# A change to a kernel

A Trainium2 kernel in Tile for eight cores. Each change is traced through the code before it is run; then its result is given, and at the end why.

## The inputs

From the reference program:

~~~python
D_MODEL = 1024
BATCH = 1
SEQ = 512
DEPTH = 1
CONV_DIM = 512
CONV_WIDTH = 3
N_HEADS = 16
N_KV_HEADS = 4
HEAD_DIM = 64
GROUP = N_HEADS // N_KV_HEADS
CMP_LEN = 32
CMP_STRIDE = 16
CMP_HIDDEN = 256
SEL_LEN = 64
SEL_TOP = 16
WINDOW = 512
Q_BLOCK = 64
N_NSA_BRANCHES = 3
D_FF = -(-8 * D_MODEL // (3 * 256)) * 256
EPS = 1e-6
Q_COLS = N_HEADS * HEAD_DIM
KV_COLS = N_KV_HEADS * HEAD_DIM
IN_SIZES = (CONV_DIM, CONV_DIM, CONV_DIM, Q_COLS,
            KV_COLS, KV_COLS, KV_COLS, KV_COLS, KV_COLS, KV_COLS,
            N_NSA_BRANCHES * N_HEADS, D_MODEL, D_MODEL)
IN_COLS = sum(IN_SIZES)
kernel_name = "hybrid_shortconv_nsa_gated_merge"
_drawn_inputs = setup_float32
def setup_float32(seed: int = 0) -> dict:
    key = jax.random.key(0)
    ks = jax.random.split(key, 20)
    L = DEPTH
    nrm = lambda k, shape, fan_in: jax.random.normal(k, shape, jnp.float32) * (fan_in ** -0.5)
    gain = lambda k, shape: 1.0 + 0.05 * jax.random.normal(k, shape, jnp.float32)
    return {
        "x": jax.random.normal(ks[0], (BATCH, SEQ, D_MODEL), jnp.float32),
        "w_in": nrm(ks[1], (L, D_MODEL, IN_COLS), D_MODEL),
        "conv_w": nrm(ks[2], (L, CONV_WIDTH, CONV_DIM), CONV_WIDTH),
        "w_conv_out": nrm(ks[3], (L, CONV_DIM, D_MODEL), CONV_DIM),
        "cmp_pos_k": 0.1 * jax.random.normal(ks[4], (L, CMP_LEN, HEAD_DIM), jnp.float32),
        "cmp_w1_k": nrm(ks[5], (L, CMP_LEN * HEAD_DIM, CMP_HIDDEN), CMP_LEN * HEAD_DIM),
        "cmp_w2_k": nrm(ks[6], (L, CMP_HIDDEN, HEAD_DIM), CMP_HIDDEN),
        "cmp_pos_v": 0.1 * jax.random.normal(ks[7], (L, CMP_LEN, HEAD_DIM), jnp.float32),
        "cmp_w1_v": nrm(ks[8], (L, CMP_LEN * HEAD_DIM, CMP_HIDDEN), CMP_LEN * HEAD_DIM),
        "cmp_w2_v": nrm(ks[9], (L, CMP_HIDDEN, HEAD_DIM), CMP_HIDDEN),
        "w_attn_out": nrm(ks[10], (L, Q_COLS, D_MODEL), Q_COLS),
        "w_o": nrm(ks[11], (L, D_MODEL, D_MODEL), D_MODEL),
        "g_mix": gain(ks[12], (L, D_MODEL)),
        "g_ffn": gain(ks[13], (L, D_MODEL)),
        "w_gate": nrm(ks[14], (L, D_MODEL, D_FF), D_MODEL),
        "w_up": nrm(ks[15], (L, D_MODEL, D_FF), D_MODEL),
        "w_down": nrm(ks[16], (L, D_FF, D_MODEL), D_FF),
        "g_final": gain(ks[17], (D_MODEL,)),
    }
def setup_float32(seed=0):
    import zlib
    import numpy as np
    out = dict(_drawn_inputs(seed))
    spreads = {}
    factors = {'cmp_pos_k': 32.685, 'cmp_pos_v': 3.527}
    for name, (base, spread) in spreads.items():
        noise = np.random.default_rng([zlib.crc32(name.encode()), seed]).standard_normal(out[name].shape)
        drawn = base * np.exp(spread * noise) if base else spread * noise
        out[name] = __import__('jax').numpy.asarray(drawn.astype(out[name].dtype))
    for name, factor in factors.items():
        out[name] = (out[name] * factor).astype(out[name].dtype)
    return out
def setup_inputs():
    return {k: jnp.asarray(v).astype(jnp.bfloat16) for k, v in setup_float32(0).items()}
~~~

## The kernel

This version passes the check below.

~~~python
from concourse import mybir
import concourse.bass as bass
from concourse.masks import make_identity, make_causal_mask
ACT = mybir.ActivationFunctionType
ALU = mybir.AluOpType
AX = mybir.AxisListType
BF = mybir.dt.bfloat16
F32 = mybir.dt.float32
I32 = mybir.dt.int32
ALL8 = ("core_a", "core_b", "hbm")
G8 = [list(range(8))]
EPS = 1e-6
NEG = -1.0e30
def input_shard_spec():
    return {
        "w_gate": (None, None, ALL8),
        "w_up": (None, None, ALL8),
        "w_down": (None, ALL8, None),
    }
def kernel(tc, ins, outs):
    nc = tc.nc
    out = outs[0]
    x = ins["x"]
    win = ins["w_in"]
    PE, DVE, SC, GP, SP = nc.tensor, nc.vector, nc.scalar, nc.gpsimd, nc.sync
    pid = nc.partition_id()
    kvh = pid // 2
    with tc.sbuf_pool(name="cst", bufs=1) as C, tc.sbuf_pool(name="wk", bufs=2) as W, \
            tc.sbuf_pool(name="tiny", bufs=4) as T, \
            tc.psum_pool(name="p2", bufs=2) as P, tc.psum_pool(name="p1", bufs=1) as P1:
        def bank(tag, shape=(128, 512), dt=F32):
            return (P if tag in ("pp", "s", "st") else P1).tile(list(shape), dt, name="b_" + tag, tag=tag)
        xtt = C.tile([128, 4, 1024], BF, name="xtt", tag="xt")
        xt = [xtt[:, t, :] for t in range(4)]
        for t in range(4):
            SP.dma_start(out=xt[t], in_=x[0, 128 * t:128 * (t + 1), :])
        gm = C.tile([8, 128], BF, name="gm")
        gf = C.tile([8, 128], BF, name="gf")
        SP.dma_start(out=gm[:], in_=ins["g_mix"][0, :].rearrange("(k p) -> k p", p=128))
        SP.dma_start(out=gf[:], in_=ins["g_ffn"][0, :].rearrange("(k p) -> k p", p=128))
        def wload(dst, start, n):
            SP.dma_start(out=dst, in_=win[0, :, bass.ds(start, n)].rearrange("(k p) f -> p k f", p=128))
        wq = C.tile([128, 8, 128], BF, name="wq")
        wkk = C.tile([128, 8, 128], BF, name="wkk")
        wvg = C.tile([128, 8, 134], BF, name="wvg")
        wg48 = C.tile([128, 8, 48], BF, name="wg48")
        wcv = C.tile([128, 8, 128], BF, name="wcv")
        wcb = C.tile([128, 8, 128], BF, name="wcb")
        wh = C.tile([128, 8, 64], BF, name="wh")
        wgc = C.tile([128, 8, 128], BF, name="wgc")
        wga = C.tile([128, 8, 128], BF, name="wga")
        wload(wkk[:, :, 0:64], 3072 + kvh * 64, 64)
        wload(wkk[:, :, 64:128], 3584 + kvh * 64, 64)
        wload(wq[:], 1536 + pid * 128, 128)
        wload(wvg[:, :, 0:64], 3328 + kvh * 64, 64)
        wload(wvg[:, :, 64:128], 3840 + kvh * 64, 64)
        wload(wg48[:], 4096, 48)
        wload(wcv[:, :, 0:64], 2560 + kvh * 64, 64)
        wload(wcv[:, :, 64:128], 2816 + kvh * 64, 64)
        wload(wcb[:, :, 0:64], 512 + pid * 64, 64)
        wload(wcb[:, :, 64:128], 0 + pid * 64, 64)
        wload(wh[:], 1024 + pid * 64, 64)
        cw = C.tile([64, 3], BF, name="cw")
        with nc.allow_non_contiguous_dma(reason="192 values"):
            SP.dma_start(out=cw[:], in_=ins["conv_w"][0, :, bass.ds(pid * 64, 64)].rearrange("k c -> c k"))
        wload(wgc[:], 4144 + pid * 128, 128)
        wload(wga[:], 5168 + pid * 128, 128)
        pos = C.tile([32, 128], BF, name="pos")
        SP.dma_start(out=pos[0:16, :], in_=ins["cmp_pos_k"][0].rearrange("(j p) d -> j (p d)", p=2))
        SP.dma_start(out=pos[16:32, :], in_=ins["cmp_pos_v"][0].rearrange("(j p) d -> j (p d)", p=2))
        w1 = [C.tile([128, 16, 256], BF, name=f"w1{n}", tag=f"w1{n}") for n in "kv"]
        w2 = [C.tile([128, 2, 64], BF, name=f"w2{n}") for n in "kv"]
        for i, n in enumerate("kv"):
            SP.dma_start(out=w1[i][:], in_=ins[f"cmp_w1_{n}"][0].rearrange("(j q) f -> q j f", q=128))
            SP.dma_start(out=w2[i][:], in_=ins[f"cmp_w2_{n}"][0].rearrange("(j q) f -> q j f", q=128))
        wco = C.tile([64, 8, 1024], BF, name="wco")
        SP.dma_start(out=wco[:], in_=ins["w_conv_out"][0].rearrange("(r p) f -> p r f", p=64))
        wao = C.tile([128, 8, 1024], BF, name="wao")
        wo = C.tile([128, 8, 1024], BF, name="wo")
        for hf in range(2):
            SP.dma_start(out=wao[:, 4 * hf:4 * hf + 4, :], in_=ins["w_attn_out"][0, 512 * hf:512 * hf + 512, :].rearrange("(r p) f -> p r f", p=128))
        for hf in range(2):
            SP.dma_start(out=wo[:, 4 * hf:4 * hf + 4, :], in_=ins["w_o"][0, 512 * hf:512 * hf + 512, :].rearrange("(r p) f -> p r f", p=128))
        xo = C.tile([128, 512], BF, name="xo")
        xr = x[0].rearrange("(t s a) f -> t s a f", s=8, a=16)
        for hf in range(2):
            for t in range(4):
                SP.dma_start(out=xo[64 * hf + 16 * t:64 * hf + 16 * t + 16, :],
                             in_=xr[t, bass.ds(pid, 1), :, 512 * hf:512 * hf + 512].rearrange("s a f -> (s a) f"))
        wg = C.tile([128, 8, 352], BF, name="wg")
        wu = C.tile([128, 8, 352], BF, name="wu")
        wd = C.tile([128, 3, 1024], BF, name="wd")
        SP.dma_start(out=wg[:], in_=ins["w_gate"][0].rearrange("(k p) f -> p k f", p=128))
        SP.dma_start(out=wu[:], in_=ins["w_up"][0].rearrange("(k p) f -> p k f", p=128))
        SP.dma_start(out=wd[:, 0:2, :], in_=ins["w_down"][0, 0:256, :].rearrange("(k p) f -> p k f", p=128))
        SP.dma_start(out=wd[0:96, 2, :], in_=ins["w_down"][0, 256:352, :])
        gfin = C.tile([128, 512], BF, name="gfin")
        for hf in range(2):
            SP.dma_start(out=gfin[64 * hf:64 * hf + 64, :], in_=ins["g_final"][512 * hf:512 * hf + 512].partition_broadcast(64))
        epst = C.tile([128, 1], F32, name="epst")
        DVE.memset(epst[:], EPS)
        warm = C.tile([128, 1], F32, name="warm")
        SC.activation(warm[:], epst[:], ACT.Sqrt)
        idn = C.tile([128, 128], BF, name="idn")
        make_identity(nc, idn[:])
        cm = C.tile([128, 128], BF, name="cm")
        make_causal_mask(nc, cm[:], mask_val=NEG)
        cmT = C.tile([128, 128], BF, name="cmT")
        GP.memset(cmT[:], 0.0)
        GP.affine_select(out=cmT[:], in_=cmT[:], compare_op=ALU.is_ge, fill=NEG, base=0, pattern=[[1, 128]], channel_multiplier=-1)
        kaug = [C.tile([66, 512], BF, name=f"kaug{b}") for b in range(2)]
        qaug = [C.tile([66, 512], BF, name=f"qaug{h}") for h in range(2)]
        for b in range(2):
            GP.memset(kaug[b][64:66, :], 0.0)
            GP.affine_select(out=kaug[b][64:66, :], in_=kaug[b][64:66, :], compare_op=ALU.not_equal, fill=1.0,
                             base=-b, pattern=[[0, 512]], channel_multiplier=1)
        vaug = C.tile([128, 2, 4, 65], BF, name="vaug")
        GP.memset(vaug[:], 1.0)
        mc = C.tile([128, 4, 32], F32, name="mc")
        GP.memset(mc[:], 0.0)
        GP.affine_select(out=mc[:], in_=mc[:], compare_op=ALU.is_ge, fill=NEG, base=-31, pattern=[[128, 4], [-16, 32]], channel_multiplier=1)
        vcb = C.tile([64, 128], BF, name="vcb")
        GP.memset(vcb[:], 0.0)
        upad = C.tile([64, 514], BF, name="upad")
        GP.memset(upad[:, 0:2], 0.0)
        pairf = C.tile([128, 2, 64], F32, name="pairf")
        GP.memset(pairf[:], 0.0)
        for hh in range(2):
            for h2 in range(2):
                GP.affine_select(out=pairf[:, hh, :], in_=pairf[:, hh, :], compare_op=ALU.not_equal, fill=1.0,
                                 base=-64 * h2, pattern=[[-1, 64]], channel_multiplier=1)
        onesf = C.tile([128, 128], F32, name="onesf")
        GP.memset(onesf[:], 1.0)
        msum = C.tile([128, 4, 64], BF, name="msum")
        GP.memset(msum[:], 0.0)
        for t in range(4):
            for r in range(8):
                GP.affine_select(out=msum[:, t, 16 * t:16 * t + 16], in_=msum[:, t, 16 * t:16 * t + 16], compare_op=ALU.not_equal, fill=1.0,
                                 base=-16 * r, pattern=[[-1, 16]], channel_multiplier=1)
        nT = C.tile([128, 8, 512], BF, name="nT", tag="big0")
        gmT = C.tile([128, 8], F32, name="gmT")
        gfT = C.tile([128, 8], F32, name="gfT")
        posT = C.tile([128, 32], BF, name="posT")
        oT = C.tile([128, 8, 64], BF, name="oT")
        bcv = C.tile([64, 8, 64], BF, name="bcv")
        Gs = C.tile([128, 8, 128], BF, name="Gs")
        oA = C.tile([128, 8, 64], BF, name="oA")
        bA = C.tile([64, 8, 64], BF, name="bA")
        GA = C.tile([128, 8, 128], BF, name="GA")
        perm = lambda ap: ap.rearrange("p (t s a) -> p t s a", t=4, s=8)
        pg = bank("m", (128, 64), BF)
        PE.transpose(pg[:, 0:8], gm[:], idn[0:8, 0:8])
        PE.transpose(pg[:, 8:16], gf[:], idn[0:8, 0:8])
        DVE.tensor_copy(gmT[:], pg[:, 0:8])
        DVE.tensor_copy(gfT[:], pg[:, 8:16])
        for t in range(4):
            ss = T.tile([128, 1], F32, name="ss")
            jk = W.tile([128, 1024], BF, name="jk")
            SC.activation(jk[:], xt[t], ACT.Square, accum_out=ss[:])
            r = T.tile([128, 1], F32, name="r")
            SC.activation(r[:], ss[:], ACT.Sqrt, scale=1.0 / 1024, bias=epst[:])
            DVE.reciprocal(r[:], r[:])
            xn = W.tile([128, 1024], BF, name="xn")
            DVE.tensor_scalar(xn[:], xt[t], r[:], None, op0=ALU.mult)
            pt = bank("pp" if t % 2 else "s", (128, 8, 128), BF)
            for k in range(8):
                PE.transpose(pt[:, k, :], xn[:, 128 * k:128 * k + 128], idn[:])
            DVE.tensor_tensor(nT[:, :, 128 * t:128 * t + 128], pt[:], gmT[:].unsqueeze(2).to_broadcast([128, 8, 128]), op=ALU.mult)
        blk = [C.tile([128, 16, 32], BF, name=f"blk{n}") for n in "kv"]
        gat = C.tile([128, 4, 6], F32, name="gat")
        def proj(w, m):
            ps = bank("pp")
            for k in range(8):
                PE.matmul(ps[0:m, :], lhsT=w[:, k, :], rhs=nT[:, k, :], start=(k == 0), stop=(k == 7))
            return ps
        ps = proj(wkk, 128)
        DVE.tensor_copy(kaug[0][0:64, :], ps[0:64, :])
        SC.copy(kaug[1][0:64, :], ps[64:128, :])
        ps = proj(wq, 128)
        SC.copy(qaug[0][0:64, :], ps[0:64, :])
        DVE.tensor_copy(qaug[1][0:64, :], ps[64:128, :])
        negm = [C.tile([128, 4, 2], BF, name=f"negm{h}") for h in range(2)]
        osum = C.tile([128, 4, 128], F32, name="osum")
        osb = C.tile([128, 4, 128], BF, name="osb")
        def row_max(h):
            mt = T.tile([128, 4, 2], F32, name="mt")
            for t in range(4):
                n = 128 * (t + 1)
                nb = 2 if t < 2 else 1
                for b0 in range(0, 2, nb):
                    s = bank("s", (128, nb, 512 // nb))
                    for bi in range(nb):
                        PE.matmul(s[:, bi, 0:n], lhsT=qaug[h][0:64, n - 128:n], rhs=kaug[b0 + bi][0:64, 0:n], start=True, stop=False)
                        PE.matmul(s[:, bi, n - 128:n], lhsT=idn[:], rhs=cm[:], start=False, stop=True)
                    DVE.tensor_reduce(mt[:, t, b0:b0 + nb], s[:, :, 0:n], axis=AX.X, op=ALU.max)
            DVE.tensor_scalar(negm[h][:], mt[:], -1.0, None, op0=ALU.mult)
            nm = bank("m", (66, 512), BF)
            for t in range(4):
                PE.transpose(nm[64:66, 128 * t:128 * t + 128], negm[h][:, t, :], idn[:])
            SC.copy(qaug[h][64:66, :], nm[64:66, :])
        def branch(h, b, first):
            pts = []
            for j in range(4):
                st = bank("st")
                n = 512 - 128 * j
                PE.matmul(st[:, 0:n], lhsT=kaug[b][:, 128 * j:128 * j + 128], rhs=qaug[h][:, 128 * j:512], start=True, stop=False)
                PE.matmul(st[:, 0:128], lhsT=idn[:], rhs=cmT[:], start=False, stop=True)
                pt = W.tile([128, 512], BF, name=f"pt{j}")
                SC.activation(pt[:, 0:n], st[:, 0:n], ACT.Exp, scale=0.125)
                pts.append(pt)
            o = bank("o", (128, 4, 65))
            for t in range(4):
                for j in range(t + 1):
                    PE.matmul(o[:, t, :], lhsT=pts[j][:, 128 * (t - j):128 * (t - j) + 128], rhs=vaug[:, b, j, :], start=(j == 0), stop=(j == t))
            ir = T.tile([128, 4], F32, name="ir")
            DVE.tensor_scalar(ir[:], o[:, :, 64], 1e-30, None, op0=ALU.max)
            DVE.reciprocal(ir[:], ir[:])
            DVE.tensor_tensor(ir[:], ir[:], gat[:, :, 2 * (b + 1) + h], op=ALU.mult)
            dst = osum[:, :, 64 * h:64 * h + 64]
            if first:
                DVE.tensor_tensor(dst, o[:, :, 0:64], ir[:].unsqueeze(2).to_broadcast([128, 4, 64]), op=ALU.mult)
            else:
                ob = W.tile([128, 4, 64], F32, name="ob")
                DVE.tensor_tensor(ob[:], o[:, :, 0:64], ir[:].unsqueeze(2).to_broadcast([128, 4, 64]), op=ALU.mult)
                DVE.tensor_tensor(dst, dst, ob[:], op=ALU.add)
        row_max(0)
        DVE.tensor_copy(wvg[:, :, 128:134].rearrange("p k (b h) -> p k b h", h=2),
                        wg48[:].rearrange("p k (b h) -> p k b h", h=16)[:, :, :, bass.ds(2 * pid, 2)])
        for t2 in range(2):
            pv = bank("m", (128, 2, 134))
            for t in range(2):
                for k in range(8):
                    tt = 2 * t2 + t
                    PE.matmul(pv[:, t, :], lhsT=nT[:, k, 128 * tt:128 * tt + 128], rhs=wvg[:, k, :], start=(k == 0), stop=(k == 7))
            for b in range(2):
                DVE.tensor_copy(vaug[:, b, 2 * t2:2 * t2 + 2, 0:64], pv[:, :, 64 * b:64 * b + 64])
            SC.activation(gat[:, 2 * t2:2 * t2 + 2, :], pv[:, :, 128:134], ACT.Tanh, scale=0.5)
        DVE.tensor_scalar(gat[:], gat[:], 0.5, 0.5, op0=ALU.mult, op1=ALU.add)
        branch(0, 0, True)
        row_max(1)
        branch(0, 1, False)
        branch(1, 0, True)
        branch(1, 1, False)
        pcb2 = proj(wcb, 128)
        ph = proj(wh, 64)
        hs = C.tile([64, 512], BF, name="hs")
        bs = C.tile([64, 512], BF, name="bs")
        SC.copy(hs[:], ph[0:64, :])
        SC.copy(bs[:], pcb2[64:128, :])
        cwf = C.tile([64, 3], F32, name="cwf")
        DVE.tensor_copy(cwf[:], cw[:])
        DVE.tensor_tensor(upad[:, 2:514], pcb2[0:64, :], hs[:], op=ALU.mult)
        cv = C.tile([64, 512], F32, name="cv")
        DVE.tensor_scalar(cv[:], upad[:, 0:512], cwf[:, 0:1], None, op0=ALU.mult)
        cv2 = C.tile([64, 512], F32, name="cv2")
        DVE.scalar_tensor_tensor(cv2[:], in0=upad[:, 1:513], scalar=cwf[:, 1:2], in1=cv[:], op0=ALU.mult, op1=ALU.add)
        cv3 = C.tile([64, 512], F32, name="cv3")
        DVE.scalar_tensor_tensor(cv3[:], in0=upad[:, 2:514], scalar=cwf[:, 2:3], in1=cv2[:], op0=ALU.mult, op1=ALU.add)
        DVE.tensor_tensor(bcv[:].rearrange("p s (t a) -> p t s a", t=4), perm(cv3[:]), perm(bs[:]), op=ALU.mult)
        for gi, w in enumerate((wgc, wga)):
            ps = proj(w, 128)
            tg = W.tile([128, 512], F32, name="tg")
            SC.activation(tg[:], ps[:], ACT.Tanh, scale=0.5)
            DVE.tensor_scalar(Gs[:, :, 64 * gi:64 * gi + 64].rearrange("p s (t a) -> p t s a", t=4), perm(tg[:]), 0.5, 0.5, op0=ALU.mult, op1=ALU.add)
        with tc.collective(replica_groups=G8, shared_outs=[GA[:], bA[:]], sems=2) as cc:
            s0, s1 = cc.sems
            i0 = cc.remote_dma_broadcast_einops(bA[:], bcv[:], remote_sem=s0, rearrange="R p S f -> S p R f")
            i1 = cc.remote_dma_broadcast_einops(GA[:], Gs[:], remote_sem=s1, rearrange="R p S f -> S p R f")
            cc.wait_inc(s0, i0, acquire=[bA[:]])
            cc.wait_inc(s1, i1, acquire=[GA[:]])
        ps = proj(wcv, 128)
        PE.transpose(pg[:, 32:64], pos[:], idn[0:32, 0:32])
        DVE.tensor_copy(posT[:], pg[:, 32:64])
        for i in range(2):
            src = ps[64 * i:64 * i + 64, :]
            for p in range(2):
                for jj in range(2):
                    ap = src[:, 16 * jj:16 * jj + 496].rearrange("d (n j p) -> d j n p", j=8, p=2)[:, :, :, p]
                    eng = SC.copy if (i + p) % 2 == 0 else DVE.tensor_copy
                    eng(blk[i][64 * p:64 * p + 64, 8 * jj:8 * jj + 8, 0:31], ap)
            DVE.tensor_copy(blk[i][:, :, 31:32], posT[:, 16 * i:16 * i + 16].unsqueeze(2))
        z = C.tile([128, 4, 32], F32, name="z")
        for i in range(2):
            pc = bank("m", (128, 2, 32))
            for hc in range(2):
                for j in range(16):
                    PE.matmul(pc[:, hc, :], lhsT=w1[i][:, j, 128 * hc:128 * hc + 128], rhs=blk[i][:, j, :], start=(j == 0), stop=(j == 15))
            pcb = T.tile([128, 2], F32, name="pcb")
            DVE.tensor_copy(pcb[:], pc[:, :, 31])
            DVE.tensor_tensor(z[:, 2 * i:2 * i + 2, :], pc[:], pcb[:].unsqueeze(2).to_broadcast([128, 2, 32]), op=ALU.add)
        z2 = C.tile([128, 4, 32], F32, name="z2")
        DVE.tensor_tensor(z2[:], z[:], z[:], op=ALU.mult)
        DVE.tensor_scalar(z2[:], z2[:], 0.044715, 1.0, op0=ALU.mult, op1=ALU.add)
        u = C.tile([128, 4, 32], F32, name="u")
        DVE.tensor_tensor(u[:], z2[:], z[:], op=ALU.mult)
        th = C.tile([128, 4, 32], F32, name="th")
        SC.activation(th[:], u[:], ACT.Tanh, scale=0.7978845608028654)
        ge = C.tile([128, 4, 32], BF, name="ge")
        DVE.scalar_tensor_tensor(ge[:], in0=th[:], scalar=1.0, in1=z[:], op0=ALU.add, op1=ALU.mult)
        pk = bank("m", (64, 128))
        for hc in range(2):
            PE.matmul(pk[:, 0:32], lhsT=w2[0][:, hc, :], rhs=ge[:, hc, :], start=(hc == 0), stop=(hc == 1))
        ge2 = C.tile([128, 2, 2, 32], BF, name="ge2")
        for d in range(2):
            DVE.tensor_copy(ge2[:, :, d, :], ge[:, 2:4, :])
        for hc in range(2):
            PE.matmul(pk[:, 64:128], lhsT=ge2[:, hc, :, :].rearrange("p a b -> p (a b)"), rhs=w2[1][:, hc, :], start=(hc == 0), stop=(hc == 1))
        kcm = C.tile([64, 32], BF, name="kcm")
        SC.activation(kcm[:], pk[:, 0:32], ACT.Copy, scale=0.5)
        SC.activation(vcb[0:32, 0:64], pk[0:32, 64:128], ACT.Copy, scale=0.5)
        SC.activation(vcb[32:64, 64:128], pk[32:64, 64:128], ACT.Copy, scale=0.5)
        sc = bank("m", (128, 4, 2, 32))
        for t in range(4):
            for h in range(2):
                PE.matmul(sc[:, t, h, :], lhsT=qaug[h][0:64, 128 * t:128 * t + 128], rhs=kcm[:], start=True, stop=True)
        sm = C.tile([128, 4, 2, 32], F32, name="sm")
        DVE.tensor_tensor(sm[:], sc[:], mc[:].unsqueeze(2).to_broadcast([128, 4, 2, 32]), op=ALU.add)
        mx = C.tile([128, 4, 2], F32, name="mxc")
        DVE.tensor_reduce(mx[:], sm[:], axis=AX.X, op=ALU.max)
        DVE.tensor_scalar(mx[:], mx[:], -1.0e20, None, op0=ALU.max)
        DVE.tensor_tensor(sm[:], sm[:], mx[:].unsqueeze(3).to_broadcast([128, 4, 2, 32]), op=ALU.subtract)
        pce = C.tile([128, 4, 2, 32], BF, name="pce")
        SC.activation(pce[:], sm[:], ACT.Exp, scale=0.125)
        dc = C.tile([128, 4, 2], F32, name="dc")
        DVE.tensor_reduce(dc[:], pce[:], axis=AX.X, op=ALU.add)
        DVE.tensor_scalar(dc[:], dc[:], 1e-30, None, op0=ALU.max)
        ic = C.tile([128, 4, 2], F32, name="ic")
        DVE.reciprocal(ic[:], dc[:])
        DVE.tensor_tensor(ic[:], ic[:], gat[:, :, 0:2], op=ALU.mult)
        pct = bank("m", (64, 512), BF)
        for t in range(4):
            PE.transpose(pct[:, 128 * t:128 * t + 128], pce[:, t].rearrange("p h n -> p (h n)"), idn[:])
        pcs = C.tile([64, 512], BF, name="pcs")
        SC.copy(pcs[:], pct[:])
        oc = bank("o", (128, 4, 2, 64))
        for t in range(4):
            PE.matmul(oc[:, t].rearrange("p h d -> p (h d)"), lhsT=pcs[:, 128 * t:128 * t + 128], rhs=vcb[:], start=True, stop=True)
        obc = C.tile([128, 4, 2, 64], F32, name="obc")
        DVE.tensor_tensor(obc[:], oc[:], ic[:].unsqueeze(3).to_broadcast([128, 4, 2, 64]), op=ALU.mult)
        DVE.tensor_tensor(osb[:], osum[:], obc[:].rearrange("p t h d -> p t (h d)"), op=ALU.add)
        pot = bank("m", (128, 512), BF)
        for t in range(4):
            PE.transpose(pot[:, 128 * t:128 * t + 128], osb[:, t, :], idn[:])
        DVE.tensor_copy(oT[:].rearrange("p s (t a) -> p t s a", t=4), perm(pot[:]))
        SC.activation(warm[:], oT[:, 0, 0:1], ACT.Square)
        SC.activation(warm[:], epst[:], ACT.Sqrt)
        with tc.collective(replica_groups=G8, shared_outs=[oA[:]], sems=1) as cc:
            (s0,) = cc.sems
            i0 = cc.remote_dma_broadcast_einops(oA[:], oT[:], remote_sem=s0, rearrange="R p S f -> S p R f")
            cc.wait_inc(s0, i0, acquire=[oA[:]])
        yc = bank("pp", (128, 8, 64))
        for c in range(8):
            for r in range(8):
                PE.matmul(yc[:, c, :], lhsT=wco[:, r, 128 * c:128 * c + 128], rhs=bA[:, r, :], start=(r == 0), stop=(r == 7))
        m1 = C.tile([128, 8, 64], F32, name="m1")
        DVE.tensor_tensor(m1[:], yc[:], GA[:, :, 0:64], op=ALU.mult)
        mix = C.tile([128, 8, 64], BF, name="mix")
        m2 = C.tile([128, 8, 64], F32, name="m2")
        for ch in range(2):
            ya = bank("s", (128, 4, 64))
            cs = slice(4 * ch, 4 * ch + 4)
            for c in range(4):
                for r in range(8):
                    cc_ = 4 * ch + c
                    PE.matmul(ya[:, c, :], lhsT=wao[:, r, 128 * cc_:128 * cc_ + 128], rhs=oA[:, r, :], start=(r == 0), stop=(r == 7))
            DVE.tensor_tensor(m2[:, cs, :], ya[:], GA[:, cs, 64:128], op=ALU.mult)
            DVE.tensor_tensor(mix[:, cs, :], m1[:, cs, :], m2[:, cs, :], op=ALU.add)
        ph = bank("st")
        for k in range(8):
            for hf in range(2):
                PE.matmul(ph[64 * hf:64 * hf + 64, :], lhsT=mix[:, k, :], rhs=wo[:, k, 512 * hf:512 * hf + 512], start=(k == 0), stop=(k == 7))
        hb = C.tile([128, 512], BF, name="hb")
        DVE.tensor_tensor(hb[:], ph[:], xo[:], op=ALU.add)
        jk2 = C.tile([128, 512], BF, name="jk2")
        ssh = C.tile([128, 1], F32, name="ssh")
        SC.activation(jk2[:], hb[:], ACT.Square, accum_out=ssh[:])
        pnt = bank("s", (128, 4, 2, 64), BF)
        for c in range(4):
            PE.transpose(pnt[:, c].rearrange("p h i -> p (h i)"), hb[:, 128 * c:128 * c + 128], idn[:])
        gh = C.tile([128, 2, 4, 64], BF, name="gh")
        for hf in range(2):
            DVE.tensor_tensor(gh[:, hf], pnt[:, :, hf, :], gfT[:, 4 * hf:4 * hf + 4].unsqueeze(2).to_broadcast([128, 4, 64]), op=ALU.mult)
        dsq = C.tile([128, 64], F32, name="dsq")
        DVE.tensor_scalar(dsq[:], pairf[:, 0, :], ssh[:], None, op0=ALU.mult)
        pss = bank("m", (128, 64))
        PE.matmul(pss[:], lhsT=onesf[:], rhs=dsq[:], start=True, stop=True)
        rr = C.tile([128, 64], F32, name="rr")
        SC.activation(rr[:], pss[:], ACT.Sqrt, scale=1.0 / 1024, bias=epst[:])
        DVE.reciprocal(rr[:], rr[:])
        n2 = [C.tile([128, 4, 64], BF, name=f"n2{i}") for i in range(2)]
        N2 = [C.tile([128, 4, 8, 64], BF, name=f"N2{i}", tag="w1" + "kv"[i]) for i in range(2)]
        for hf in range(2):
            DVE.tensor_tensor(n2[hf][:], gh[:, hf], rr[:].unsqueeze(1).to_broadcast([128, 4, 64]), op=ALU.mult)
        SC.activation(warm[:], rr[:, 0:1], ACT.Silu)
        h32 = C.tile([128, 512], F32, name="h32")
        DVE.tensor_tensor(h32[:], ph[:], xo[:], op=ALU.add)
        hlo = C.tile([128, 512], BF, name="hlo")
        DVE.tensor_tensor(hlo[:], h32[:], hb[:], op=ALU.subtract)
        with tc.collective(replica_groups=G8, shared_outs=[N2[0][:], N2[1][:]], sems=2) as cc:
            for hf in range(2):
                i0 = cc.remote_dma_broadcast_einops(N2[hf][:], n2[hf][:], remote_sem=cc.sems[hf], repeat="R p c f -> S p c R f")
            for hf in range(2):
                cc.wait_inc(cc.sems[hf], i0, acquire=[N2[hf][:]])
        act = C.tile([128, 3, 512], BF, name="act")
        Dtt = C.tile([128, 2, 4, 512], BF, name="Dtt", tag="xt")
        Dt = [Dtt[:, i] for i in range(2)]
        RS = [C.tile([128, 4, 512], BF, name=f"RS{i}") for i in range(2)]
        FA = C.tile([128, 8, 512], BF, name="FA", tag="big0")
        psf = bank("o")
        for hf in range(2):
            for i, src in enumerate((hb, hlo)):
                PE.matmul(psf[64 * hf:64 * hf + 64, :], lhsT=idn[:, 64 * hf:64 * hf + 64], rhs=src[:], start=(i == 0), stop=False)
        gps = [bank("pp"), bank("pp"), bank("s"), bank("s"), bank("st"), bank("st")]
        ms = (128, 128, 96)
        for kh in range(2):
            for j in range(3):
                for g, w in enumerate((wg, wu)):
                    for k in range(4):
                        PE.matmul(gps[2 * j + g][0:ms[j], :], lhsT=w[:, 4 * kh + k, 128 * j:128 * j + ms[j]],
                                  rhs=N2[kh][:, k].rearrange("p r i -> p (r i)"), start=(kh == 0 and k == 0), stop=(kh == 1 and k == 3))
        pr = lambda ap: ap.rearrange("p (s t a) -> p s t a", s=8, t=4)
        for j in range(3):
            m = ms[j]
            sg = W.tile([128, 512], F32, name="sg")
            SC.activation(sg[0:m, :], gps[2 * j][0:m, :], ACT.Silu)
            DVE.tensor_tensor(act[0:m, j, :].rearrange("p (t s a) -> p s t a", t=4, s=8), pr(sg[0:m, :]), pr(gps[2 * j + 1][0:m, :]), op=ALU.mult)
        tags = ["pp", "s", "st", "pp", "s", "st", "pp", "s"]
        for hf in range(2):
            for t in range(4):
                pd = bank(tags[4 * hf + t])
                for j in range(3):
                    PE.matmul(pd[:], lhsT=act[0:ms[j], j, 128 * t:128 * t + 128], rhs=wd[0:ms[j], j, 512 * hf:512 * hf + 512], start=(j == 0), stop=(j == 2))
                (SC.copy if t % 2 else DVE.tensor_copy)(Dt[hf][:, t, :], pd[:])
        SC.activation(warm[:], Dt[1][:, 3, 0:1], ACT.Square)
        SC.activation(warm[:], epst[:], ACT.Sqrt)
        with tc.collective(replica_groups=G8, shared_outs=[RS[0][:], RS[1][:]], sems=2) as cc:
            for hf in range(2):
                i0 = cc.remote_dma_broadcast_einops(RS[hf][:], Dt[hf], remote_sem=cc.sems[hf], rearrange="R (S a) t f -> S (R a) t f")
            for hf in range(2):
                cc.wait_inc(cc.sems[hf], i0, acquire=[RS[hf][:]])
        for hf in range(2):
            for t in range(4):
                PE.matmul(psf[64 * hf:64 * hf + 64, :], lhsT=msum[:, t, :], rhs=RS[hf][:, t, :], start=False, stop=(t == 3))
        FO = C.tile([128, 512], BF, name="FO")
        ssf = C.tile([128, 1], F32, name="ssf")
        SC.activation(jk2[:], psf[:], ACT.Square, accum_out=ssf[:])
        psr = bank("m", (128, 1))
        PE.matmul(psr[:], lhsT=pairf[:].rearrange("p a b -> p (a b)"), rhs=ssf[:], start=True, stop=True)
        rf = C.tile([128, 1], F32, name="rf")
        SC.activation(rf[:], psr[:], ACT.Sqrt, scale=1.0 / 1024, bias=epst[:])
        DVE.reciprocal(rf[:], rf[:])
        DVE.scalar_tensor_tensor(FO[:], in0=psf[:], scalar=rf[:], in1=gfin[:], op0=ALU.mult, op1=ALU.mult)
        with tc.collective(replica_groups=G8, shared_outs=[FA[:]], sems=1) as cc:
            (s0,) = cc.sems
            i0 = cc.remote_dma_broadcast_einops(FA[:], FO[:], remote_sem=s0, repeat="R p f -> S p R f")
            cc.wait_inc(s0, i0, acquire=[FA[:]])
        orr = out[0].rearrange("(t r a) f -> t a r f", t=4, r=8)
        for hf in range(2):
            for t in range(4):
                p0 = 64 * hf + 16 * t
                SP.dma_start(out=orr[t, :, :, 512 * hf:512 * hf + 512], in_=FA[p0:p0 + 16, :, :])
~~~

## The check

Each version is built for the chip and then run in the instruction-level simulator with its race detector on. The run must end, and the outputs must be finite and agree with the reference within bounds. A version can fail by a data race, a semaphore race, a deadlock, NaN or inf, wrong values, a read of memory that it has not written, or a refusal by the build. The simulator fills memory that was never written with NaN and refuses most reads of bytes that still belong to an earlier tile. Tile gives a tile its slot at its first write; tiles of one tag take their slots in the order in which the code first writes them, while other ready work may be reordered; a deadlock over slots is found when the kernel is built.

## Change 1, to the kernel above

~~~diff
--- before.py
+++ after.py
@@ -1,5 +1,6 @@
 from concourse import mybir
 import concourse.bass as bass
+from concourse.libnrt import get_dma_mask_from_physical, logical_to_physical_core_id, PhysicalAddress
 from concourse.masks import make_identity, make_causal_mask
 ACT = mybir.ActivationFunctionType
 ALU = mybir.AluOpType
@@ -452,8 +453,15 @@
         DVE.scalar_tensor_tensor(FO[:], in0=psf[:], scalar=rf[:], in1=gfin[:], op0=ALU.mult, op1=ALU.mult)
         with tc.collective(replica_groups=G8, shared_outs=[FA[:]], sems=1) as cc:
             (s0,) = cc.sems
-            i0 = cc.remote_dma_broadcast_einops(FA[:], FO[:], remote_sem=s0, repeat="R p f -> S p R f")
-            cc.wait_inc(s0, i0, acquire=[FA[:]])
+            for arm in tc.SwitchCoreId([mybir.EngineType.Pool]):
+                me = arm.logical % 8
+                dst = logical_to_physical_core_id(arm.logical - me, arm.node_id_4 & 1, trn_type="TRN2")
+                mask = get_dma_mask_from_physical(arm.pa.phys, dst)
+                pa = PhysicalAddress.from_phys(dst)
+                cc.remote_dma(FA[:, me, :], FO[:], remote_sem=s0, pid=pa.pnc, routing_id=pa.rid, dma_engine_mask=mask)
+                tot = sum(bin(get_dma_mask_from_physical(logical_to_physical_core_id(arm.logical - me + r, arm.node_id_4 & 1, trn_type="TRN2"), dst)).count("1") for r in range(8))
+                if me == 0:
+                    cc.wait_inc(s0, tot, acquire=[FA[:]])
         orr = out[0].rearrange("(t r a) f -> t a r f", t=4, r=8)
         for hf in range(2):
             for t in range(4):
~~~

### Trace

1. Hunk 1 adds an import of three helpers. Hunk 2, in the last collective, drops the broadcast of `FO` into `FA` and its unconditional `wait_inc`. In their place, each arm of `tc.SwitchCoreId([mybir.EngineType.Pool])` sends one `cc.remote_dma` of `FO[:]` into `FA[:, me, :]` at core `dst`, and waits on `s0` only if `me == 0`. The tiles touched are `FO`, `FA` (tag "big0", shared with `nT`) and semaphore `s0`. The out DMAs are unchanged.

2. Shapes. `FO` is [128, 512] BF and `FA[:, me, :]` is [128, 512] of [128, 8, 512]. For me=0 the slice is FA[:, 0, :], for me=3 it is FA[:, 3, :], for me=7 it is FA[:, 7, :]. All are in bounds, of equal size and disjoint. `FA` has the same size and tag as before, so space does not move.

3. Destination by hand. For logical 0: me=0, and `arm.logical - me` = 0. For logical 3: me=3, base 0. For logical 7: me=7, base 0. So `dst` is core 0's physical id in every arm. All eight sends go to one core; the old `repeat="R p f -> S p R f"` filled `FA` on all eight.

4. Semaphore count. Does `tot` agree with what arrives? `tot` sums the bits of `get_dma_mask_from_physical(source r, dst)` for r = 0..7, and each send uses that same function of its own core and `dst` as `dma_engine_mask`. If each engine in the mask raises `s0` by one, core 0 receives exactly `tot`. The Trainium skill's page "DMA: Bandwidth & Descriptors" says that each participating engine's last descriptor is a strongly ordered +1, landing after that engine's data. The library lines for a remote send are left out, so whether the sender adds an excess is not shown. On the visible arithmetic the wait on core 0 is met only when all eight blocks are in.

5. Ownership of the slot on core 0. Could a peer write `FA` while core 0 still reads `nT`? `nT` is last read by `proj(wcv, 128)`, well before the N2 and RS exchanges, and `shared_outs=[FA[:]]` declares the buffer to the collective. The RS exchange also requires core 0's `Dt`, which comes long after those projections. A late reader of `nT` on core 0 is therefore not found.

6. Source side. Is `FO` complete before the send? `DVE.scalar_tensor_tensor(FO[:], ...)` writes all 128 partitions and 512 columns, and `cc.remote_dma` takes `FO[:]` as its input, so Tile records the dependency across DVE and Pool. `FO` is not rewritten afterwards.

7. The removed wait on the other cores. On core 3, `me == 0` is false, so its arm issues one send and no `wait_inc`. Does anything else put data into core 3's `FA`? The send's first argument names `FA[:, 3, :]`, but `pid=pa.pnc, routing_id=pa.rid` direct those bytes to core 0. No arm has `dst` = 3, and no other printed line writes `FA`.

8. Reads on core 3. `SP.dma_start(out=orr[t, :, :, 512 * hf:512 * hf + 512], in_=FA[p0:p0 + 16, :, :])` stands outside the switch and runs on every core. First trip hf=0, t=0: p0=0, partitions 0-15, all 8 blocks. Middle trip hf=1, t=0: p0=64, partitions 64-79. Last trip hf=1, t=3: p0=112, partitions 112-127. Each trip reads 16 × 8 × 512 elements of local `FA`. On core 3 none of these was written as `FA`.

9. What do those bytes hold? `FA` takes the slot of `nT`, which the RMS-norm stage filled with normalized activations. On cores 1 to 7 the bytes are therefore either the earlier tile's or, if marked fresh on handover, unwritten. The stated simulator rules refuse the first, and the second is a read of memory that it has not written, which the check lists as a failure. No guard such as a core test around the out DMAs closes this. Waiting longer would not help either, since nothing is addressed to those cores.

10. Would a checker that compares only core 0's output excuse it? The output selection is not printed. Even so, the refused read happens during execution on cores 1 to 7, before any comparison. Core 0 alone would have correct rows.

11. Weighing. The certain fault on every schedule is the read of `FA` on seven cores that receive nothing into it. A builder refusal over an acquire in only one arm, or a semaphore mismatch, would rest on unseen code. The forecast is a failure by a read of memory never written as this tile, still holding `nT`.

Verdict before the run: it reads memory that it has not written, or goes out of bounds (chance of passing: 14 in 100).

### Result

The version read memory that it had not written, or went out of bounds.

~~~text
concourse.bass_interp.WorkerFailure: Worker process crashed during simulation: 2 (exit code 1), 3 (exit code 1), 4 (exit code 1), 5 (exit code 1), 6 (exit code 1), 7 (exit code 1), 8 (exit code 1)
Worker 2 raised RuntimeError: Attempt to read data for sbuf tensor FA_1146 (id: 148) accessed memory that's potentially conflicting with
- nT_343 (line 141, id: 48)
(The other workers' errors are in this exception's `raised`, and on stderr.)
~~~

## Trying a fix

Steps 7 to 9 found it. Worker 2's message pairs FA_1146 (id 148) with nT_343 (line 141, id 48), the earlier tile of tag "big0". Workers 2 to 8 are likely cores 1 to 7. Only core 0 gathers, so the stores need a core 0 guard.

~~~diff
--- before.py
+++ after.py
@@ -464,6 +464,7 @@
                     cc.wait_inc(s0, tot, acquire=[FA[:]])
         orr = out[0].rearrange("(t r a) f -> t a r f", t=4, r=8)
-        for hf in range(2):
-            for t in range(4):
-                p0 = 64 * hf + 16 * t
-                SP.dma_start(out=orr[t, :, :, 512 * hf:512 * hf + 512], in_=FA[p0:p0 + 16, :, :])
+        with tc.If(pid < 1):
+            for hf in range(2):
+                for t in range(4):
+                    p0 = 64 * hf + 16 * t
+                    SP.dma_start(out=orr[t, :, :, 512 * hf:512 * hf + 512], in_=FA[p0:p0 + 16, :, :])
~~~

Only core 0 now reads FA, after all eight blocks have arrived, so the refused read is gone. The main risk is that the check also compares the outputs of cores 1 to 7, which stay unwritten. Smaller risks are the hand-computed count tot and the build of the runtime condition. Together these weigh almost as much as the chance of passing. Chance of passing: 50 in 100.

The patched version passed the check.

The run confirms that guarding the stores ends the refused read, and that the check does not need stores from cores 1 to 7. It was not run on a chip. For the check the patch cures the fault: the seven cores no longer read `FA`. It keeps the sends and the wait of the change, and gives up the output stores on those cores. That workers 2 to 8 are cores 1 to 7 remains likely.

## Why change 1 failed

The deciding rule is the check's stated one: the simulator refuses most reads of bytes that still belong to an earlier tile, and the stores' reads of `FA` are among them. Before the change, the broadcast with `repeat="R p f -> S p R f"` filled `FA` on every core, and the count that `wait_inc` announced held the stores until it had. The missing `wait_inc` in seven arms is not the cause, since no wait brings data sent elsewhere. A chip running the failing version would likely store stale bytes on those cores, in outputs that the check does not need, with core 0's result unaffected (not run).

On a chip. Only the checker objects to this; by the code and the pages no harm to the result on a chip follows (not run).

The trace in hindsight. The forecast of the trace was right. Steps 7, 8 and 9 decided it and hold. The result settles step 9's either-or: the bytes still counted as `nT`'s. Its sentence on a core test is true only as a remark that the failing version has no such guard. The patched version adds exactly that, `with tc.If(pid < 1):`, and passes.

The pass also bears on the output selection that step 10 leaves open, since seven cores without output stores do no harm to the comparison. Step 4's equality of `tot` with the arrivals rested on library lines that are left out. The patched version keeps the sends and the wait as they are, and its pass bears them out in the simulator. No second fault showed.

To carry over. When a broadcast is replaced by sends to one core, list which cores still read the destination tile and who writes it there locally, above all where the tile's tag reuses an earlier tile's slot.
